# A change to a kernel

A Trainium2 kernel in raw Bass. Each change is traced through the code before it is run; then its result is given, and at the end why.

## The inputs

From the reference program:

~~~python
D_MODEL = 1024
BATCH = 1
SEQ = 1024
DEPTH = 1
D_MIX = D_MODEL
S5_WIDTH = D_MIX // 2
S5_GROUP = 16
S5_GROUPS = S5_WIDTH // S5_GROUP
S5_STATE = 64
S5_MAX_RE = -1e-4
DN_HEADS = 4
DN_HEAD_DIM = 128
DN_WIDTH = DN_HEADS * DN_HEAD_DIM
DN_CONV = 5
DN_CHUNK = 64
IN_COLS = S5_WIDTH + 4 * DN_WIDTH + 4 * DN_HEADS
N_EXPERT_GROUPS = 4
EXPERTS_PER_GROUP = 8
N_EXPERTS = N_EXPERT_GROUPS * EXPERTS_PER_GROUP
TOP_K = 2
D_EXPERT = 512
MOE_BLOCK = 128
NORM_EPS = 1e-6
kernel_name = 'hybrid_s5_gdn_hier_moe_encoder'
~~~

The reference program's inputs, by name, type and shape:

~~~text
x: float32 [1, 1024, 1024]
norm_mix: float32 [1, 1024]
w_in: float32 [1, 1024, 2576]
s5_lam_re: float32 [1, 2, 32, 64]
s5_lam_im: float32 [1, 2, 32, 64]
s5_log_dt: float32 [1, 2, 32]
s5_b_re: float32 [1, 2, 32, 64, 16]
s5_b_im: float32 [1, 2, 32, 64, 16]
s5_c_re: float32 [1, 2, 32, 16, 64]
s5_c_im: float32 [1, 2, 32, 16, 64]
s5_d: float32 [1, 512]
s5_w_glu: float32 [1, 512, 512]
s5_b_glu: float32 [1, 512]
gdn_conv_w: float32 [1, 5, 1536]
gdn_a_log: float32 [1, 2, 4]
gdn_dt_bias: float32 [1, 2, 4]
gdn_norm_w: float32 [1, 128]
w_out: float32 [1, 1024, 1024]
norm_ffn: float32 [1, 1024]
router_w_group: float32 [1, 1024, 4]
router_b_group: float32 [1, 4]
router_w_expert: float32 [1, 4, 1024, 8]
router_b_expert: float32 [1, 4, 8]
expert_w_gate: float32 [1, 32, 1024, 512]
expert_w_up: float32 [1, 32, 1024, 512]
expert_w_down: float32 [1, 32, 512, 1024]
norm_final: float32 [1024]
~~~

## The kernel

This version passes the check below. Parts that the changes do not touch are left out, as marked.

~~~python
from contextlib import ExitStack, contextmanager
import math
import concourse.bass as bass
from concourse import mybir
F32 = mybir.dt.float32
F32R = mybir.dt.float32r
I32 = mybir.dt.int32
U32 = mybir.dt.uint32
ALU = mybir.AluOpType
ACT = mybir.ActivationFunctionType
AX = mybir.AxisListType
P = 128
D = 1024
L = 1024
KT = D // P
TT = L // P
H = 4
# ... lines 18 to 21 left out
GC = 16
# ... lines 23 to 31 left out
DE = 512
# ... lines 33 to 36 left out
class Steps:
    def __init__(self, eng, sem):
        self.eng, self.sem, self.n = eng, sem, 0
    def __call__(self, ins):
        self.n += 1
        ins.then_inc(self.sem, 1)
        return self.n
    def done(self, n=None):
        self.eng.wait_ge(self.sem, self.n if n is None else n)
# ... lines 46 to 49 left out
    def sb(self, name, shape, dt=F32, side="left"):
        return self.stack.enter_context(self.nc.sbuf_tensor(name, shape, dt, side=side))
    def ps(self, name, shape, dt=F32):
        return self.stack.enter_context(self.nc.psum_tensor(name, shape, dt))
    def sem(self, name):
        self.sems.append(self.nc.alloc_semaphore(name))
        return self.sems[-1]
# ... lines 57 to 67 left out
    step = Steps(pool, made)
# ... lines 69 to 71 left out
    step(pool.affine_select(out=c["ident"][:], in_=one, compare_op=ALU.is_equal, fill=0.0, base=0,
                            pattern=[[1, P]], channel_multiplier=-1))
    step(pool.affine_select(out=c["upto"][0][:], in_=one, compare_op=ALU.is_ge, fill=0.0, base=0,
                            pattern=[[1, P]], channel_multiplier=-1))
    step(pool.affine_select(out=c["upto"][1][:], in_=one, compare_op=ALU.is_ge, fill=0.0, base=0,
                            pattern=[[-1, P]], channel_multiplier=1))
# ... lines 78 to 94 left out
    hT = core.sb("hT", [P, KT, L])
# ... lines 96 to 126 left out
    tr_ev = core.sem("rows_out")
# ... lines 128 to 171 left out
            def silu(j):
                act.wait_ge(cv, j + 1)
                if j >= 1:
                    act.wait_ge(tr, j)
                act.activation(act_t[:], acc[:, j % 2, :], ACT.Silu).then_inc(sl, 1)
# ... lines 177 to 332 left out
            def rows_out(j):
                dve.wait_ge(tr, j + 1)
                if j == 0:
                    dve.wait_ge(x_tr, 2 * KT)
                dve.tensor_copy(rows[j // 4][:, :, (j % 4) * P:(j % 4 + 1) * P],
                                tr_ps[:, j % 2].rearrange("p a (t n) -> p (a t) n", n=P)).then_inc(tr_ev, 1)
# ... lines 339 to 404 left out
        self.ld, self.v, self.s, self.m = (core.sem("gate_" + n) for n in ("ld", "dve", "act", "pe"))
# ... lines 406 to 412 left out
        self.step = step = Steps(dve, self.v)
# ... lines 414 to 421 left out
        step(dve.scalar_tensor_tensor(out=self.tb["g"][:], in0=t1[:], scalar=-1.0,
                                      in1=par[:, 1:2, :].broadcast_to([P, TT, 8]),
                                      op0=ALU.mult, op1=ALU.mult))
    def totals(self, dve):
        tb, step, bank = self.tb, self.step, self.bank
        dve.wait_ge(self.m, 1)
        step(dve.tensor_copy(tb["G"][:, :, 0:4], bank[:, 0:32].rearrange("p (t h) -> p t h", h=4)))
        step(dve.tensor_copy(tb["G"][:, :, 4:8], bank[:, 32:64].rearrange("p (t h) -> p t h", h=4)))
        step(dve.tensor_copy(self.t2[:], bank[:, 64:128].rearrange("p (t h) -> p t h", h=8)))
        step.done()
        step(dve.tensor_tensor(self.t3[:], self.t2[:], tb["G"][:], ALU.subtract))
# ... lines 433 to 479 left out
        for name, lv, at in steps:
            for d in range(2):
                yield name, lv, at, d
def delta_net(nc, core, c, a, out, tb, o_sum):
# ... lines 484 to 496 left out
    S = {n: [core.sem(f"dn_{n}{d}") for d in range(2)] for n in names}
# ... lines 498 to 508 left out
    with nc.Block() as block:
# ... lines 510 to 580 left out
        def _(dve):
# ... lines 582 to 586 left out
            for name, lv, t, d in delta_schedule():
# ... lines 588 to 591 left out
                    dve.tensor_tensor(e_b[d][:, 0], per_head(tb["G"], t, d), V[d][:], ALU.subtract
                                      ).then_inc(S["diff"][d], 1)
# ... lines 594 to 627 left out
                elif name == "new_state":
                    wait("av", d, t + 1)
                    wait("o_part", d, t + 1)
                    dst = o_sum[:, ch, :].rearrange("p (h n) -> p h n", h=H) if t < TT // 2 else tmp_b[d][:, 0]
# ... lines 632 to 709 left out
def s5_cooked(flat):
    parts, at = {}, 0
# ... lines 712 to 719 left out
class s5_discretised:
    def __init__(self, core, c, a, space, results, banks, dram):
        DJ = 2 * NP5
        self.c, self.a, self.banks, self.dram = c, a, banks, dram
        at = 0
# ... lines 725 to 731 left out
        self.raw = take(3 * P)[0:DJ].rearrange("p (i n) -> p i n", i=3)
# ... lines 733 to 736 left out
        self.tmp = results[:, COOKED_COLS:COOKED_COLS + DJ * GC]
        self.ld, self.v, self.acts, self.m, self.ev, self.spilled = (
            core.sem("s5d_" + n) for n in ("ld", "dve", "act", "pe", "c_out", "spilled"))
# ... lines 740 to 742 left out
    def loads(self, eng):
        a, ld = self.a, self.ld
# ... lines 745 to 760 left out
    def turn(self, pe):
# ... lines 762 to 793 left out
    def first(self, dve):
        self.step = Steps(dve, self.v)
# ... lines 796 to 798 left out
    def factors(self, dve):
        DJ, s, lam, step, made = 2 * NP5, self.s, self.lam, self.step, self.made
# ... lines 801 to 803 left out
        def ew(dst, x, y, op, mark=None, n=1):
# ... lines 805 to 819 left out
        step(STT(out=s[:, TH], in0=s[:, T1], scalar=-6.28125, in1=s[:, TH], op0=ALU.mult, op1=ALU.add))
        step.done()
        step(STT(out=s[:, TH], in0=s[:, T1], scalar=-(TWO_PI - 6.28125), in1=s[:, TH],
                 op0=ALU.mult, op1=ALU.add))
# ... lines 824 to 836 left out
        step(STT(out=s[:, EM], in0=s[:, TN], scalar=2.0, in1=s[:, T2], op0=ALU.mult, op1=ALU.mult))
# ... lines 838 to 841 left out
        step(STT(out=s[:, T1], in0=s[:, SH], scalar=-2.0, in1=s[:, SH], op0=ALU.mult, op1=ALU.mult))
# ... lines 843 to 867 left out
        tmp = self.tmp[:, 0:4 * DJ].rearrange("p (k n) -> p k n", k=4)
# ... lines 869 to 890 left out
        dve.tensor_scalar(out["npi"], out["pw"][:, 1], -1.0, None, ALU.mult).then_inc(made["cooked"], 1)
# ... lines 892 to 895 left out
        "M": core.sb("s5_M", [P, NG, P]),
# ... lines 897 to 899 left out
def s5_mixer(nc, core, c, a, cooked, cooked_ld, uT, yT, G, x1, wo, next_ld):
    tb, k5 = s5_tables(core, G, x1), s5_cooked(cooked[:])
    E, G, M = tb["E"], tb["G"], tb["M"]
# ... lines 903 to 908 left out
    tmp = [small[:, 0:2304], small[:, 2304:4608]]
# ... lines 910 to 914 left out
    ramp = core.sb("s5_ramp", [P, NC5])
# ... lines 916 to 918 left out
    dd = core.sb("s5_diag", [2 * GC, NP5, GC])
# ... lines 920 to 922 left out
    sg = free[:, 4 * L:6 * L].rearrange("p (k n) -> p k n", k=2)
    wg = free[:, 6 * L:8 * L].rearrange("p (k n) -> p k n", k=4)
    vps = core.ps("s5_v", [P, 2, 2, 2, NC5])
    tps = core.ps("s5_tps", [P, 4, 512])
    kps = core.ps("s5_kps", [P, 2, 512])
    yps = tps[:].rearrange("p (b h) (j n) -> p b h j n", b=2, j=4)
    names = ("ld vmm rot z scan back state ymm yout turned gelu glu gate out "
             "ramp bd0 bd E_made E_im E_turned E_out angles twiddle G0 G1 dve pool k_mm k_out kernel M dd").split()
    S = {n: core.sem("s5m_" + n) for n in names}
    cosv = tb["cos"].rearrange("p (d j) n -> p d j n", d=2)
    sinv = tb["sin"].rearrange("p (d j) n -> p d j n", d=2)
    def EB(ri):
# ... lines 935 to 937 left out
    def power(d, ri, lo, n, reverse):
        dj = slice(NP5 * d, NP5 * d + NP5)
# ... lines 940 to 945 left out
    def after(eng, step, dst, x, y, op, mark=None):
        step.done()
        ins = eng.tensor_tensor(dst, x, y, op)
        if mark is None:
            step(ins)
        else:
            ins.then_inc(S[mark], 1)
    def make_G(eng, step, d):
        dj = slice(NP5 * d, NP5 * d + NP5)
        pr, pi, npi = (power(d, ri, 0, 9, d == 1) for ri in range(3))
        cr, ci = along(k5["C"][:, 0, dj, :], 9), along(k5["C"][:, 1, dj, :], 9)
        gr, gn = G[:, 0, dj], G[:, 1, dj]
        t = tmp[d].rearrange("p (j k q) -> p j k q", j=NP5, k=9)
        after(eng, step, gr, cr, pr, ALU.mult)
        after(eng, step, t, ci, pi, ALU.mult)
        after(eng, step, gr, gr, t, ALU.subtract)
        after(eng, step, gn, cr, npi, ALU.mult)
        after(eng, step, t, ci, pr, ALU.mult)
        after(eng, step, gn, gn, t, ALU.subtract, f"G{d}")
    def E_factors(d):
        dj = slice(NP5 * d, NP5 * d + NP5)
        return (power(d, 0, 0, T5, d == 0), power(d, 1, 0, T5, d == 0),
                along(k5["B"][:, 0, dj, :], T5), along(k5["B"][:, 1, dj, :], T5))
    def E_term(x):
        return x.rearrange("p (j k q) -> p j k q", j=NP5, k=T5)
    def make_E_re(eng, step, d, t, mark=None):
        pr, pi, br, bi = E_factors(d)
        er, t = E_term(ysf[:, 0:2048]), E_term(t)
        after(eng, step, er, pr, br, ALU.mult)
        after(eng, step, t, pi, bi, ALU.mult)
        after(eng, step, er, er, t, ALU.subtract, mark)
    def make_E_im(eng, step, d, t, mark):
        pr, pi, br, bi = E_factors(d)
        ei, t = E_term(ysf[:, 2048:4096]), E_term(t)
        after(eng, step, ei, pr, bi, ALU.mult)
        after(eng, step, t, pi, br, ALU.mult)
        after(eng, step, ei, ei, t, ALU.add, mark)
    def load_M(eng, h):
        eng.wait_ge(S["kernel"], 1)
        with nc.allow_non_contiguous_dma(reason="rows of 512 bytes"):
            for t in range(T5):
# ... lines 987 to 989 left out
                ).then_inc(S["M"], 16)
    with nc.Block() as block:
# ... lines 992 to 1003 left out
        def _(pe):
# ... lines 1005 to 1015 left out
            def outputs(j):
# ... lines 1017 to 1019 left out
                for h in range(2):
                    g = 2 * j + h
                    dst = yps[:, (j // 4) % 2, h, j % 4, :]
                    rows = slice(NS * h, NS * h + NS)
                    pe.matmul(dst, uT[:, g, :], M[:, g, :], start=True, stop=False)
                    for d in range(2):
                        for ri in range(2):
                            mm = pe.matmul(dst, st[rows, j % 2, d, ri, :],
                                           G[rows, ri, NP5 * d + j, 1 - d:1 - d + T5, :]
                                           .rearrange("p k q -> p (k q)"),
                                           start=False, stop=d == 1 and ri == 1)
                mm.then_inc(S["ymm"], 1)
            for n in range(16):
                pe.wait_ge(S["E_made"], n // 8 + 1)
                if n == 8:
                    pe.wait_ge(S["E_im"], 1)
                if n >= 4:
                    pe.wait_ge(S["E_out"], n - 3)
                for x in range(4):
                    j, ri = (2 * n + x // 2) % NP5, x % 2
                    mm = pe.transpose(tps[:, n % 4, x * P:(x + 1) * P], EB(ri)[:, j, :], c["ident"][:])
                mm.then_inc(S["E_turned"], 1)
            pe.wait_ge(S["bd"], 3)
            pe.wait_ge(S["G0"], 1)
            pe.wait_ge(S["G1"], 1)
            for n in range(8):
                d, q = 1 - n // 4, n % 4
                if n >= 2:
                    pe.wait_ge(S["k_out"], n - 1)
                for x in range(4):
                    dj = NP5 * d + 4 * q + x
                    for ri in range(2):
                        mm = pe.matmul(kps[0:2 * GC, n % 2, x * P:(x + 1) * P], BD[:, ri, dj, :],
                                       G[:, ri, dj, d:d + T5, :].rearrange("p k q -> p (k q)"),
                                       start=ri == 0, stop=ri == 1)
                mm.then_inc(S["k_mm"], 1)
            pe.wait_ge(S["E_out"], 16)
            inputs(0)
            inputs(1)
            for j in range(NP5):
                if j + 2 < NP5:
                    inputs(j + 2)
                if j == 0:
                    pe.wait_ge(S["M"], 16 * 2 * T5)
# ... lines 1064 to 1075 left out
            pe.wait_ge(S["ld"], 32)
# ... lines 1077 to 1085 left out
        def _(dve):
            step = Steps(dve, S["dve"])
            step(dve.memset(half_pi[:], math.pi / 2))
            dve.wait_ge(cooked_ld, 16)
            make_E_re(dve, step, 0, tmp[0][:, 0:2048])
            make_E_im(dve, step, 0, tmp[0][:, 0:2048], "E_made")
            dve.wait_ge(S["E_made"], 1)
            dve.wait_ge(S["ramp"], 1)
            tau = k5["tau"].rearrange("p (j o) -> p j o", o=1).broadcast_to([P, 2 * NP5, NC5])
            rmp = ramp[:].rearrange("p (o n) -> p o n", o=1).broadcast_to([P, 2 * NP5, NC5])
            after(dve, step, tb["sin"], tau, rmp, ALU.mult)
            step.done()
            step(dve.tensor_scalar(tb["cos"], tb["sin"], MAGIC, MAGIC, ALU.add, ALU.subtract))
            after(dve, step, tb["sin"], tb["sin"], tb["cos"], ALU.subtract, "angles")
            dve.wait_ge(S["E_turned"], 8)
            make_E_re(dve, step, 1, tmp[0][:, 0:2048], "E_made")
            dve.wait_ge(S["E_made"], 2)
            dve.wait_ge(S["bd0"], 1)
            for h in range(2):
                rows = slice(NS * h, NS * h + NS)
                dve.tensor_copy(BD[rows, :, :, h * GC:(h + 1) * GC], k5["B"][rows]).then_inc(S["bd"], 1)
            dve.tensor_tensor(dm[:], c["ident"][0:2 * GC, 0:GC], c["ident"][0:2 * GC, GC:2 * GC], ALU.add
                              ).then_inc(S["bd"], 1)
            make_G(dve, step, 0)
            dve.wait_ge(S["bd"], 3)
            dve.wait_ge(S["dd"], 16)
            dve.tensor_tensor(dd[:], Dc[:].rearrange("p (j o) -> p j o", o=1).broadcast_to([2 * GC, NP5, GC]),
                              dm[:].rearrange("p (o q) -> p o q", o=1).broadcast_to([2 * GC, NP5, GC]), ALU.mult
                              ).then_inc(S["dd"], 1)
            dve.wait_ge(S["E_turned"], 16)
            for n in range(8):
                q = n % 4
                dve.wait_ge(S["k_mm"], n + 1)
                kp = kps[0:2 * GC, n % 2, :].rearrange("p (j k q) -> p j k q", j=4, k=T5)
                if n < 4:
                    dve.tensor_copy(KK[:, 4 * q:4 * q + 4, 0:T5, :], kp).then_inc(S["k_out"], 1)
                else:
                    step(dve.tensor_copy(KK[:, 4 * q:4 * q + 4, T5:KKn, :], kp[:, :, 1:T5, :]))
                    dve.wait_ge(S["k_out"], 4 + q)
                    mid = KK[:, 4 * q:4 * q + 4, T5 - 1, :]
                    dve.tensor_tensor(mid, mid, kp[:, :, 0, :], ALU.add).then_inc(S["k_out"], 1)
            dve.wait_ge(S["k_out"], 8)
            dve.wait_ge(S["dd"], 17)
            step.done()
            mid = KK[:, :, T5 - 1, :]
            dve.tensor_tensor(mid, mid, dd[:], ALU.add).then_inc(S["kernel"], 1)
            dve.wait_ge(S["twiddle"], 3)
            for slot in range(2):
                for ri in range(2):
                    dve.memset(st[:, slot, 0, ri, 0:1], 0.0).then_inc(S["out"], 1)
                    dve.memset(st[:, slot, 1, ri, NC5 - 1:NC5], 0.0).then_inc(S["out"], 1)
# ... lines 1137 to 1157 left out
            for m in range(4):
                dve.wait_ge(S["gate"], m + 1)
                dve.tensor_tensor(yT[:, m, :], yg[:, m, :], sg[:, m % 2, :], ALU.mult).then_inc(S["out"], 1)
        @block.gpsimd
        def _(pool):
            step = Steps(pool, S["pool"])
            pool.iota(ramp[:], [[1, NC5]], base=0, channel_multiplier=0,
                      allow_small_or_imprecise_dtypes=True).then_inc(S["ramp"], 1)
            pool.memset(BD[:], 0.0).then_inc(S["bd0"], 1)
            pool.wait_ge(cooked_ld, 16)
            make_G(pool, step, 1)
            pool.wait_ge(S["G1"], 1)
            pool.wait_ge(S["E_turned"], 8)
            make_E_im(pool, step, 1, tmp[1][:, 0:2048], "E_im")
            n = NC5 - 1
            for j in range(NP5):
                b = j % 2
                pool.wait_ge(S["scan"], 4 * (j + 1))
                if j:
# ... lines 1177 to 1184 left out
                pool.tensor_tensor(st[:, b, 0, 0, 1:], back[:, 0, 0, 0, 0:n], back[:, 1, 0, 1, 0:n],
                                   ALU.subtract).then_inc(S["state"], 1)
                pool.tensor_tensor(st[:, b, 0, 1, 1:], back[:, 0, 0, 1, 0:n], back[:, 1, 0, 0, 0:n],
                                   ALU.add).then_inc(S["state"], 1)
                pool.tensor_tensor(st[:, b, 1, 0, 0:n][:, ::-1], back[:, 0, 1, 0, 0:n], back[:, 1, 1, 1, 0:n],
                                   ALU.subtract).then_inc(S["state"], 1)
# ... lines 1191 to 1193 left out
        def _(act):
            def evacuate_E(d):
                for n in range(8 * d, 8 * d + 8):
                    act.wait_ge(S["E_turned"], n + 1)
                    act.activation(E[:, 2 * n:2 * n + 2].rearrange("p j r n -> p (j r n)"), tps[:, n % 4, :], ACT.Copy
                                   ).then_inc(S["E_out"], 1)
            evacuate_E(0)
            act.wait_ge(S["angles"], 1)
# ... lines 1202 to 1229 left out
def gated_norm(nc, core, c, a, o_sum, zs, ydn, s5_dram, cooked, cooked_ld):
# ... lines 1231 to 1236 left out
    ld, sqd, red, rtd, rsd, nrm, turned, out, gated = (core.sem("gn_" + n) for n in
# ... lines 1238 to 1287 left out
def out_projection(nc, core, c, a, ys5, ydn, x1, wo, sq, next_ld, logits, h_dram, filled):
# ... lines 1289 to 1295 left out
    hT = core.sb("h_turned", [P, 2, KT, P])
# ... lines 1297 to 1306 left out
    S = {n: core.sem("op_" + n) for n in names}
    store = [S["store0"], S["store1"]]
# ... lines 1309 to 1314 left out
    with nc.Block() as block:
# ... lines 1316 to 1335 left out
        def _(pe):
            def project(t):
                if t >= 2:
                    pe.wait_ge(S["x1"], t - 1)
                for half in range(2):
                    for k in range(KT):
# ... lines 1342 to 1345 left out
                        hi, lo = y_hi[:, t % 2, k, :], y_lo[:, t % 2, k, :]
                        w_hi, w_lo = piece(wo_hi, k, half), piece(wo_lo, k, half)
                        dst = mm_ps[:, t % 2, half, :]
# ... lines 1349 to 1458 left out
        "count": core.sb("block_count", [P, 1], I32),
# ... lines 1460 to 1462 left out
def router(nc, core, c, a, logits, rt, wg, wu, early):
# ... lines 1464 to 1481 left out
    slot = core.sb("r_slot", [P, 2, TT])
# ... lines 1483 to 1486 left out
    pg, v, s, m, hit = (core.sem("r_" + n) for n in "pool dve act pe hit".split())
# ... lines 1488 to 1493 left out
    with nc.Block() as block:
# ... lines 1495 to 1501 stand in the diff
            step(pool.iota(iota[:], [[1, P]], base=0, channel_multiplier=0, allow_small_or_imprecise_dtypes=True))
# ... lines 1503 to 1513 left out
        def _(pe):
            pe.wait_ge(s_ready[2], 1)
            pe.wait_ge(pg, 3)
            flat = both[:].rearrange("p t e -> p (t e)")
            pe.matmul(ps[:, 0, 0:TT * NEXP], strict[:], flat, start=True, stop=True)
            pe.matmul(ps[:, 1, 0:TT * NEXP], c["ones"][:], flat, start=True, stop=True).then_inc(m, 1)
# ... lines 1520 to 1524 left out
        def _(dve):
# ... lines 1526 to 1606 left out
            seq(lambda: dve.tensor_copy(rt["count"][:], blocks[:, 1, NEXP - 1:NEXP]))
            dve.wait_ge(m, 2)
# ... lines 1609 to 1621 stand in the diff
    u_ps = core.ps("up_mm", [P, 512])
# ... lines 1623 to 1631 stand in the diff
    w_up = a["expert_w_up"].rearrange("o e (p k) n -> p (o e) k n", k=KT)
# ... lines 1633 to 1638 stand in the diff
            with eng.If(q * 12 < count):
                with eng.Fori(0, 6) as r:
# ... lines 1641 to 1643 left out
    with nc.Block() as block:
        @block.sync
        def _(sp):
# ... lines 1647 to 1677 stand in the diff
            def gather(s, b, wait_idx):
                pool.tensor_copy(idx[:, s:s + 1], rt["slot_tok"][:, bass.ds(b, 1)]).then_inc(S["idx"], 1)
                pool.wait_ge(S["idx"], wait_idx)
                pool.sem_inc(S["turn"], 1)
                pool.indirect_dma_start(out=xg[:, s, :], out_offset=None, in_=h_dram,
                                        in_offset=bass.IndirectOffsetOnAxis(ap=idx[:, s:s + 1], axis=0)
                                        ).then_inc(gathered[s], 16)
            gather(0, 0, 1)
            with pairs(pool, count) as i:
                for s in range(2):
                    b = i * 2 + s
                    with pool.If(b < count):
                        pool.wait_ge(S["x_turned"], b + 1)
                        gather(1 - s, b + 1, b + 2)
            pool.wait_ge(gathered[0], 16 * (count // 2 + 1))
            pool.wait_ge(gathered[1], 16 * ((count + 1) // 2))
            pool.sem_inc(S["turn"], 1)
# ... lines 1695 to 1830 stand in the diff
    sq = core.sb("cb_sq", [P, D])
    nf = core.sb("norm_final_row", [P, D])
# ... lines 1833 to 1835 left out
    stored = [core.sem(f"cb_stored{s}") for s in range(2)]
    add, sqd, msd, rtd, rsd, res_s = (core.sem("cb_" + n) for n in "add sq ms rt rs res".split())
    out_rows = out.rearrange("b (t p) d -> p (b t) d", p=P)
    with nc.Block() as block:
# ... lines 1840 to 1849 left out
        def _(sp):
            sp.dma_start(nf[:], a["norm_final"].rearrange("(o n) -> o n", o=1).partition_broadcast(P)
                         ).then_inc(par, 16)
            for t in range(TT):
                sp.wait_ge(res_s, t + 1)
                sp.dma_start(out_rows[:, t, :], res[:, t % 2, :]).then_inc(stored[t % 2], 16)
            for s in range(2):
                sp.wait_ge(stored[s], 16 * TT // 2)
# ... lines 1858 to 1891 left out
def hybrid_encoder(nc, a, out):
# ... lines 1893 to 1895 left out
    with ExitStack() as whole:
        core = Core(nc, whole)
        c = constants(core)
        filled = core.sem("expert_rows_filled")
        with ExitStack() as late:
            lc = Core(nc, late)
            with ExitStack() as mixers:
                mc = Core(nc, mixers)
                with ExitStack() as pre:
                    pc = Core(nc, pre)
                    cooked_ld = pc.sem("s5_cooked_ld")
# ... lines 1907 to 1924 left out
                    G = gw[:].rearrange("p (i j k q) -> p i j k q", i=2, k=T5 + 1, q=GC)
# ... lines 1926 to 1928 left out
                    with ExitStack() as s:
                        s5_mixer(nc, Core(nc, s), c, a, cooked, cooked_ld, o["uT"], ys5, G, x1, wo, next_ld)
                with ExitStack() as s:
                    out_projection(nc, Core(nc, s), c, a, ys5, ydn, x1, wo, sq, next_ld, logits, h_dram, filled)
# ... lines 1933 to 1939 stand in the diff
                with ExitStack() as s:
                    experts(nc, Core(nc, s), c, a, rt, h_dram, y_dram, wg, wu, early)
# ... lines 1942 to 1947 left out
def kernel(**inputs):
# ... lines 1949 to 1961 left out
~~~

## The check

Each version is built for the chip and then run in the instruction-level simulator with its race detector on. The run must end, and the outputs must be finite and agree with the reference within bounds. A version can fail by a data race, a semaphore race, a deadlock, NaN or inf, wrong values, a read of memory that it has not written, or a refusal by the build. The simulator fills memory that was never written with NaN and refuses most reads of bytes that still belong to an earlier tile.

## Change 1, to the kernel above

~~~diff
--- before.py
+++ after.py
@@ -1495,7 +1495,7 @@
         @block.sync
         def _(sp):
             for w, name in ((wg, "expert_w_gate"), (wu, "expert_w_up")):
-                sp.dma_start(w[:, 0], a[name][0, 0].rearrange("(p k) n -> p k n", k=KT)).then_inc(early, 16)
+                sp.dma_start(w[:], a[name][0, 0].rearrange("(p k) n -> p k n", k=KT)).then_inc(early, 16)
         @block.gpsimd
         def _(pool):
             step = Steps(pool, pg)
@@ -1609,13 +1609,16 @@
             seq(lambda: dve.tensor_copy(rt["slot_tok"][:, 0:NB], ps[:, 2, 0:NB]))
 def experts(nc, core, c, a, rt, h_dram, y_dram, wg, wu, early):
     KD = DE // P
-    wd = core.sb("w_down", [P, 2, KD, D])
+    wd = core.sb("w_down", [P, KD, D])
     idx = core.sb("gather_idx", [P, 2], I32)
     xg = core.sb("gathered", [P, 2, D])
-    xT = core.sb("gathered_T", [P, 2, KT, P])
+    xT_hi, xT_lo = core.sb("gathered_T_hi", [P, KT, P], F32R), core.sb("gathered_T_lo", [P, KT, P], F32R)
     sg = core.sb("silu_gate", [P, DE])
     hid = core.sb("hidden", [P, DE])
-    wd_hi, wd_lo = core.sb("w_down_hi", [P, KD, D], F32R), core.sb("w_down_lo", [P, KD, D], F32R)
+    RING = 4
+    PIECE = KT * DE // 2
+    hi = core.sb("w_hi", [P, RING, PIECE], F32R)
+    lo = core.sb("w_lo", [P, RING, PIECE], F32R)
     hT_hi, hT_lo = core.sb("hidden_T_hi", [P, KD, P], F32R), core.sb("hidden_T_lo", [P, KD, P], F32R)
     y = core.sb("expert_out", [P, 2, D])
     g_ps = core.ps("gate_mm", [P, 512])
@@ -1623,9 +1626,10 @@
     x_ps = core.ps("x_turned", [P, 2, 512])
     h_ps = core.ps("h_turned_ps", [P, 512])
     y_ps = core.ps("down_mm", [P, 2, 512])
-    names = "gate_mm up_mm x_turned xT silu hid h_turned hT down_mm y_out idx turn w_hi w_lo".split()
+    names = ("piece_hi piece_lo piece_mm gate_mm up_mm x_turned xT_hi xT_lo silu hid h_turned hT_hi hT_lo down_mm "
+             "y_out idx turn").split()
     S = {n: core.sem("ex_" + n) for n in names}
-    ld = {n: [core.sem(f"ex_ld_{n}{s}") for s in range(2)] for n in "gud"}
+    ld = [core.sem(f"ex_ld{j}") for j in range(6)]
     gathered = [core.sem(f"ex_gathered{s}") for s in range(2)]
     stored = [core.sem(f"ex_stored{s}") for s in range(2)]
     w_gate = a["expert_w_gate"].rearrange("o e (p k) n -> p (o e) k n", k=KT)
@@ -1633,6 +1637,14 @@
     w_down = a["expert_w_down"].rearrange("o e (p k) n -> p (o e) k n", k=KD)
     y_blocks = y_dram.rearrange("(b p) d -> b p d", p=P)
     PAIRS = (MAXB + 1) // 2
+    def raw(j):
+        w, half = ((wg, wu, wd)[j // 2], j % 2)
+        n = (KD if j >= 4 else KT) // 2
+        return w[:, half * n:half * n + n, :]
+    def flat(j):
+        return raw(j).rearrange("p k n -> p (k n)")
+    def slot(s, j):
+        return (6 * s + j) % RING
     @contextmanager
     def pairs(eng, count):
         with eng.Fori(0, PAIRS // 6) as q:
@@ -1647,31 +1659,32 @@
             count = sp.value_load(rt["count"][0:1, 0:1], min_val=16, max_val=MAXB)
             def expert(b):
                 return sp.value_load(rt["block"][0:1, bass.ds(b, 1)], min_val=0, max_val=NEXP - 1)
-            def load_gate_up(b, s):
-                e = expert(b)
-                sp.wait_ge(S["up_mm"], b + 1)
-                sp.dma_start(wg[:, s], w_gate[:, bass.ds(e, 1)].rearrange("p o k n -> p (o k) n")
-                             ).then_inc(ld["g"][s], 16)
-                sp.dma_start(wu[:, s], w_up[:, bass.ds(e, 1)].rearrange("p o k n -> p (o k) n")
-                             ).then_inc(ld["u"][s], 16)
-            def load_down(b, s):
-                e = expert(b)
-                sp.wait_ge(S["down_mm"], b + 1)
-                sp.dma_start(wd[:, s], w_down[:, bass.ds(e, 1)].rearrange("p o k n -> p (o k) n")
-                             ).then_inc(ld["d"][s], 16)
+            def load(j, e):
+                w = (w_gate, w_up, w_down)[j // 2]
+                n = (KD if j >= 4 else KT) // 2
+                half = j % 2
+                sp.dma_start(raw(j), w[:, bass.ds(e, 1), half * n:half * n + n, :].rearrange("p o k n -> p (o k) n")
+                             ).then_inc(ld[j], 16)
             sp.wait_ge(early, 32)
             first = expert(0)
             with sp.If(first < 1):
-                sp.sem_inc(ld["g"][0], 16)
-                sp.sem_inc(ld["u"][0], 16)
+                for j in range(4):
+                    sp.sem_inc(ld[j], 16)
             with sp.If(first > 0):
-                load_gate_up(0, 0)
+                for j in range(4):
+                    load(j, first)
             with pairs(sp, count) as i:
                 for b, s in odd_and_even(i):
                     with sp.If(b < count):
-                        load_gate_up(b, s)
+                        e = expert(b)
+                        for j in range(4):
+                            sp.wait_ge(S["piece_lo"], b * 6 + (j - 5))
+                            load(j, e)
                     with sp.If(b < count + 1):
-                        load_down(b - 1, 1 - s)
+                        e = expert(b - 1)
+                        for j in (4, 5):
+                            sp.wait_ge(S["piece_lo"], b * 6 + (j - 5))
+                            load(j, e)
         @block.gpsimd
         def _(pool):
             count = pool.value_load(rt["count"][0:1, 0:1], min_val=16, max_val=MAXB)
@@ -1695,136 +1708,174 @@
         @block.tensor
         def _(pe):
             count = pe.value_load(rt["count"][0:1, 0:1], min_val=16, max_val=MAXB)
-            pe.sem_inc(S["up_mm"], 2)
-            pe.sem_inc(S["down_mm"], 2)
             def turn_rows(s):
                 for k in range(KT):
                     mm = pe.transpose(x_ps[:, k // 4, (k % 4) * P:(k % 4 + 1) * P], xg[:, s, k:D:KT],
                                       c["ident"][:])
                 mm.then_inc(S["x_turned"], 1)
-            def times_gate(s):
-                for k in range(KT):
-                    mm = pe.matmul(g_ps[:], xT[:, s, k, :], wg[:, s, k, :], start=k == 0, stop=k == KT - 1)
-                mm.then_inc(S["gate_mm"], 1)
-            def times_up(s):
-                for k in range(KT):
-                    mm = pe.matmul(u_ps[:], xT[:, s, k, :], wu[:, s, k, :], start=k == 0, stop=k == KT - 1)
-                mm.then_inc(S["up_mm"], 1)
+            def times_rows(dst, s, j, lo_count, mark):
+                pe.wait_ge(S["piece_lo"], lo_count)
+                at = slot(s, j)
+                for x in range(KT // 2):
+                    k = (j % 2) * (KT // 2) + x
+                    cols = slice(x * DE, x * DE + DE)
+                    pe.matmul(dst, xT_hi[:, k, :], hi[:, at, cols], start=k == 0, stop=False)
+                    pe.matmul(dst, xT_hi[:, k, :], lo[:, at, cols], start=False, stop=False)
+                    mm = pe.matmul(dst, xT_lo[:, k, :], hi[:, at, cols], start=False, stop=k == KT - 1)
+                mm.then_inc(S["piece_mm"], 1)
+                if mark:
+                    pe.sem_inc(S[mark], 1)
             def turn_hidden(b):
-                pe.wait_ge(S["hid"], b + 1)
+                pe.wait_ge(S["hid"], b)
                 for k in range(KD):
                     mm = pe.transpose(h_ps[:, k * P:(k + 1) * P], hid[:, k:DE:KD], c["ident"][:])
                 mm.then_inc(S["h_turned"], 1)
-            def times_down(b):
-                pe.wait_ge(S["hT"], b * 2)
-                pe.wait_ge(S["y_out"], b * 2)
-                for half in range(2):
-                    pe.wait_ge(S["w_lo"], b * 2 + half - 1)
-                    cols = slice(half * 512, half * 512 + 512)
-                    for k in range(KD):
-                        dst = y_ps[:, half, :]
-                        pe.matmul(dst, hT_hi[:, k, :], wd_hi[:, k, cols], start=k == 0, stop=False)
-                        pe.matmul(dst, hT_hi[:, k, :], wd_lo[:, k, cols], start=False, stop=False)
-                        mm = pe.matmul(dst, hT_lo[:, k, :], wd_hi[:, k, cols], start=False, stop=k == KD - 1)
-                mm.then_inc(S["down_mm"], 1)
+            def times_down(b, s):
+                pe.wait_ge(S["hT_lo"], b)
+                pe.wait_ge(S["y_out"], b)
+                for j in (4, 5):
+                    pe.wait_ge(S["piece_lo"], b * 6 + (j + 1))
+                    at = slot(s, j)
+                    for x in range(KD // 2):
+                        k = (j - 4) * (KD // 2) + x
+                        for half in range(2):
+                            cols = slice(x * D + half * 512, x * D + half * 512 + 512)
+                            dst = y_ps[:, half, :]
+                            pe.matmul(dst, hT_hi[:, k, :], hi[:, at, cols], start=k == 0, stop=False)
+                            pe.matmul(dst, hT_hi[:, k, :], lo[:, at, cols], start=False, stop=False)
+                            mm = pe.matmul(dst, hT_lo[:, k, :], hi[:, at, cols], start=False, stop=k == KD - 1)
+                    mm.then_inc(S["piece_mm"], 1)
             pe.wait_ge(gathered[0], 16)
             turn_rows(0)
-            pe.wait_ge(ld["g"][0], 16)
-            pe.wait_ge(S["xT"], 1)
-            times_gate(0)
-            pe.wait_ge(ld["u"][0], 16)
-            times_up(0)
+            pe.wait_ge(S["xT_lo"], 1)
+            for j in range(4):
+                times_rows((g_ps, u_ps)[j // 2][:], 0, j, j + 1, None)
+            pe.wait_ge(S["piece_mm"], 4)
+            pe.sem_inc(S["piece_mm"], 2)
             pe.wait_ge(gathered[1], 16)
             turn_rows(1)
             with pairs(pe, count) as i:
                 for b, s in odd_and_even(i):
                     with pe.If(b < count):
-                        pe.wait_ge(ld["g"][s], i * 16 + (16 if s else 32))
-                        pe.wait_ge(S["xT"], b + 1)
-                        pe.wait_ge(S["silu"], b + 1)
-                        times_gate(s)
+                        pe.wait_ge(S["xT_lo"], b + 1)
+                        pe.wait_ge(S["silu"], b)
+                        times_rows(g_ps[:], s, 0, b * 6 + 1, None)
+                        times_rows(g_ps[:], s, 1, b * 6 + 2, None)
                         turn_hidden(b)
-                        pe.wait_ge(ld["u"][s], i * 16 + (16 if s else 32))
-                        times_up(s)
+                        times_rows(u_ps[:], s, 2, b * 6 + 3, None)
+                        times_rows(u_ps[:], s, 3, b * 6 + 4, None)
                         pe.wait_ge(gathered[1 - s], i * 16 + 32)
                         turn_rows(1 - s)
-                        times_down(b)
+                        times_down(b, s)
                     with pe.If(b == count):
                         turn_hidden(b)
-                        times_down(b)
+                        times_down(b, s)
         @block.scalar
         def _(act):
             count = act.value_load(rt["count"][0:1, 0:1], min_val=16, max_val=MAXB)
-            act.sem_inc(S["silu"], 1)
-            act.sem_inc(S["y_out"], 2)
+            act.sem_inc(S["y_out"], 1)
             for s in range(2):
                 act.sem_inc(stored[s], 16)
-            def rows_out(s):
-                act.activation(xT[:, s].rearrange("p k n -> p (k n)"), x_ps[:].rearrange("p a n -> p (a n)"),
-                               ACT.Copy).then_inc(S["xT"], 1)
-            def split_down(b, s, i):
-                act.wait_ge(ld["d"][s], i * 16 + 16)
-                act.wait_ge(S["down_mm"], b + 1)
-                for half in range(2):
-                    cols = slice(half * 512, half * 512 + 512)
-                    act.activation(wd_hi[:, :, cols], wd[:, s, :, cols], ACT.Copy).then_inc(S["w_hi"], 1)
-            def store(b, s, i):
-                act.wait_ge(S["down_mm"], b + 2)
-                act.wait_ge(stored[s], i * 16 + 16)
-                act.activation(y[:, s, 0:512], y_ps[:, 0, :], ACT.Copy).then_inc(S["y_out"], 1)
-                act.wait_ge(S["y_out"], b * 2 + 2)
-                act.dma_start(y_blocks[bass.ds(b - 1, 1)].rearrange("o p d -> p (o d)"), y[:, s, :]
-                              ).then_inc(stored[s], 16)
-            act.wait_ge(S["x_turned"], 1)
+            def rows_out(b):
+                act.wait_ge(S["x_turned"], b + 1)
+                act.activation(xT_hi[:].rearrange("p k n -> p (k n)"), x_ps[:].rearrange("p a n -> p (a n)"),
+                               ACT.Copy).then_inc(S["xT_hi"], 1)
+            def split(s, j, loaded, mm_count):
+                act.wait_ge(ld[j], loaded)
+                if mm_count is not None:
+                    act.wait_ge(S["piece_mm"], mm_count)
+                act.activation(hi[:, slot(s, j), :], flat(j), ACT.Copy).then_inc(S["piece_hi"], 1)
+            def silu(mm_count):
+                act.wait_ge(S["piece_mm"], mm_count)
+                act.activation(sg[:], g_ps[:], ACT.Silu).then_inc(S["silu"], 1)
             rows_out(0)
-            act.wait_ge(S["gate_mm"], 1)
-            act.activation(sg[:], g_ps[:], ACT.Silu).then_inc(S["silu"], 1)
-            act.wait_ge(S["x_turned"], 2)
+            for j in range(4):
+                split(0, j, 16, None)
+            silu(2)
+            act.wait_ge(S["piece_hi"], 4)
+            act.sem_inc(S["piece_hi"], 2)
+            split(1, 0, 32, 3)
+            split(1, 1, 32, 4)
             rows_out(1)
+            split(1, 2, 32, 5)
+            split(1, 3, 32, 6)
             with pairs(act, count) as i:
                 for b, s in odd_and_even(i):
                     with act.If(b < count + 1):
-                        split_down(b, 1 - s, i)
+                        for j in (4, 5):
+                            split(s, j, b * 16, b * 6 + (j - 3))
                     with act.If(b < count):
-                        act.wait_ge(S["gate_mm"], b + 1)
-                        act.wait_ge(S["hid"], b + 1)
-                        act.activation(sg[:], g_ps[:], ACT.Silu).then_inc(S["silu"], 1)
-                        act.wait_ge(S["x_turned"], b + 2)
-                        rows_out(1 - s)
+                        act.wait_ge(S["hid"], b)
+                        silu(b * 6 + 2)
                     with act.If(b < count + 1):
-                        store(b, 1 - s, i)
+                        act.wait_ge(S["h_turned"], b)
+                        act.activation(hT_hi[:].rearrange("p k n -> p (k n)"), h_ps[:], ACT.Copy
+                                       ).then_inc(S["hT_hi"], 1)
+                    with act.If(b + 1 < count):
+                        split(1 - s, 0, b * 16 + 32, b * 6 + 3)
+                        split(1 - s, 1, b * 16 + 32, b * 6 + 4)
+                    with act.If(b < count):
+                        rows_out(b + 1)
+                    with act.If(b + 1 < count):
+                        split(1 - s, 2, b * 16 + 32, b * 6 + 5)
+                        split(1 - s, 3, b * 16 + 32, b * 6 + 6)
+                    with act.If(b < count + 1):
+                        act.wait_ge(S["piece_mm"], b * 6 + 6)
+                        act.wait_ge(stored[1 - s], i * 16 + 16)
+                        act.activation(y[:, 1 - s, :], y_ps[:].rearrange("p a n -> p (a n)"), ACT.Copy
+                                       ).then_inc(S["y_out"], 1)
+                        act.wait_ge(S["y_out"], b + 1)
+                        act.dma_start(y_blocks[bass.ds(b - 1, 1)].rearrange("o p d -> p (o d)"), y[:, 1 - s, :]
+                                      ).then_inc(stored[1 - s], 16)
             act.wait_ge(stored[0], 16 * ((count + 1) // 2) + 16)
             act.wait_ge(stored[1], 16 * (count // 2) + 16)
             act.activation(sg[:, 0:1], c["ones"][:, 0:1], ACT.Copy)
         @block.vector
         def _(dve):
             count = dve.value_load(rt["count"][0:1, 0:1], min_val=16, max_val=MAXB)
-            dve.sem_inc(S["hid"], 1)
-            dve.wait_ge(S["up_mm"], 3)
-            dve.wait_ge(S["silu"], 2)
-            dve.tensor_tensor(hid[:], sg[:], u_ps[:], ALU.mult).then_inc(S["hid"], 1)
+            def rest(s, j, n):
+                dve.wait_ge(S["piece_hi"], n)
+                at = slot(s, j)
+                dve.tensor_tensor(lo[:, at, :], flat(j), hi[:, at, :].bitcast(F32), ALU.subtract
+                                  ).then_inc(S["piece_lo"], 1)
+            def rows_rest(b):
+                dve.wait_ge(S["xT_hi"], b + 1)
+                dve.tensor_tensor(xT_lo[:].rearrange("p k n -> p (k n)"), x_ps[:].rearrange("p a n -> p (a n)"),
+                                  xT_hi[:].rearrange("p k n -> p (k n)").bitcast(F32), ALU.subtract
+                                  ).then_inc(S["xT_lo"], 1)
+            def hidden(b, mm_count):
+                dve.wait_ge(S["piece_mm"], mm_count)
+                dve.wait_ge(S["silu"], b + 1)
+                dve.tensor_tensor(hid[:], sg[:], u_ps[:], ALU.mult).then_inc(S["hid"], 1)
+            rows_rest(0)
+            for j in range(4):
+                rest(0, j, j + 1)
+            dve.wait_ge(S["piece_lo"], 4)
+            dve.sem_inc(S["piece_lo"], 2)
+            rest(1, 0, 7)
+            rest(1, 1, 8)
+            hidden(0, 4)
+            rows_rest(1)
+            rest(1, 2, 9)
+            rest(1, 3, 10)
             with pairs(dve, count) as i:
                 for b, s in odd_and_even(i):
                     with dve.If(b < count + 1):
-                        dve.wait_ge(S["h_turned"], b)
-                        dve.wait_ge(S["down_mm"], b + 1)
-                        hi, lo = (x[:].rearrange("p k n -> p (k n)") for x in (hT_hi, hT_lo))
-                        dve.tensor_copy(hi, h_ps[:]).then_inc(S["hT"], 1)
-                        dve.wait_ge(S["hT"], b * 2 - 1)
-                        dve.tensor_tensor(lo, h_ps[:], hi.bitcast(F32), ALU.subtract).then_inc(S["hT"], 1)
-                        for half in range(2):
-                            cols = slice(half * 512, half * 512 + 512)
-                            dve.wait_ge(S["w_hi"], b * 2 + half - 1)
-                            dve.tensor_tensor(wd_lo[:, :, cols], wd[:, 1 - s, :, cols],
-                                              wd_hi[:, :, cols].bitcast(F32), ALU.subtract).then_inc(S["w_lo"], 1)
+                        for j in (4, 5):
+                            rest(s, j, b * 6 + (j + 1))
+                        dve.wait_ge(S["hT_hi"], b)
+                        dve.tensor_tensor(hT_lo[:].rearrange("p k n -> p (k n)"), h_ps[:],
+                                          hT_hi[:].rearrange("p k n -> p (k n)").bitcast(F32), ALU.subtract
+                                          ).then_inc(S["hT_lo"], 1)
+                    with dve.If(b + 1 < count):
+                        rest(1 - s, 0, b * 6 + 7)
+                        rest(1 - s, 1, b * 6 + 8)
                     with dve.If(b < count):
-                        dve.wait_ge(S["up_mm"], b + 3)
-                        dve.wait_ge(S["silu"], b + 2)
-                        dve.tensor_tensor(hid[:], sg[:], u_ps[:], ALU.mult).then_inc(S["hid"], 1)
-                    with dve.If(b < count + 1):
-                        dve.wait_ge(S["down_mm"], b + 2)
-                        dve.wait_ge(stored[1 - s], i * 16 + 16)
-                        dve.tensor_copy(y[:, 1 - s, 512:], y_ps[:, 1, :]).then_inc(S["y_out"], 1)
+                        hidden(b, b * 6 + 4)
+                        rows_rest(b + 1)
+                    with dve.If(b + 1 < count):
+                        rest(1 - s, 2, b * 6 + 9)
+                        rest(1 - s, 3, b * 6 + 10)
 def combine(nc, core, c, a, x1, rt, y_dram, out):
     rows = core.sb("expert_rows", [P, 4, 2, D])
     res = core.sb("result", [P, 2, D])
@@ -1933,7 +1984,7 @@
             rt = router_tables(lc)
             with ExitStack() as moe:
                 ec = Core(nc, moe)
-                wg, wu = ec.sb("w_gate", [P, 2, KT, DE]), ec.sb("w_up", [P, 2, KT, DE])
+                wg, wu = ec.sb("w_gate", [P, KT, DE]), ec.sb("w_up", [P, KT, DE])
                 early = ec.sem("expert_0_ld")
                 with ExitStack() as s:
                     router(nc, Core(nc, s), c, a, logits, rt, wg, wu, early)
~~~

### Trace

1. Hunks in order.
 - Router: `w[:, 0]` becomes `w[:]`, because `wg` and `wu` lose their slot dimension.
 - Buffers: `wd` [P,4,1024]; `xT` becomes `xT_hi`/`xT_lo`; `wd_hi`/`wd_lo` become rings `hi`/`lo` [P,4,2048] in F32R.
 - Semaphores: `piece_hi`, `piece_lo`, `piece_mm`, `xT_hi`, `xT_lo`, `hT_hi`, `hT_lo`, and `ld[0..5]`. Helpers: `raw`, `flat`, `slot`.
 - SP: half-matrix loads, gated by `piece_lo`.
 - PE: three matmuls per k for gate and up; six pieces per trip; initial increments rewritten.
 - Act: `split`, `silu`, `rows_out`, the `hT_hi` copy, and the whole `y` store.
 - DVE: `rest`, `rows_rest`, `hidden`, `hT_lo`.
 - Caller: `wg`, `wu` are [P,KT,DE].

2. Space and shapes. The changed buffers were wd 32 KiB, xT 8, wd_hi/lo 32, and wg/wu 64, which is 136 KiB per partition. They are now 16 + 8 + 64 + 32 = 120 KiB. The total shrinks. `PIECE` = 8*512/2 = 2048. A down half is 2*1024 = 2048, so `flat(j)` has the size of a ring slot in both cases. `w[:]` matches the [P,8,512] source.

3. Ring numbering. Is `slot(s, j) = (6*s + j) % 4` consistent with a running piece number n = 6b+j? 6b mod 4 is 0 for even b and 2 for odd b, so it is n mod 4. Reusing a slot needs piece n-4 to be consumed, so `piece_mm` must be at least n-3. Piece 6 waits for 3 and piece 7 for 4. In the loop, j=4 waits for `b*6 + (j - 3)` = 6b+1 = n-3, and piece 6(b+1) waits for 6b+3. All of them match the ring as long as every piece number is really counted.

4. Start. PE does pieces 0..3, waits for `piece_mm` 4, then `pe.sem_inc(S["piece_mm"], 2)` gives 6. Act does the same for `piece_hi` and DVE for `piece_lo`. The wait before each jump orders it behind the completions, so the threshold 5 can only be met by the jump. The counts of the missing pieces 4 and 5 of trip 0 are thus supplied by hand.

5. Loads. For b=1, SP waits for `piece_lo` at least 1+j, which is the low part of piece j taken from `wg` or `wu`. For j=4,5 it waits for 5 and 6, met by the jump. For b=2, j=4 it waits for 11. DVE gives 7, 8, 9, 10 for pieces of trip 1 and 11 in the loop. So each overwrite follows both readers, since `rest` itself follows `piece_hi`. Two loads on one `ld[j]` are never in flight together. Thresholds: `ld[0..3]` for expert b+1 is 16(b+2) = `b * 16 + 32`; `ld[4]` in trip b is 16b. Both agree.

6. Trip b=1, s=1. Act: `split(1,4,16,7)` needs `piece_mm` 7. PE: `xT_lo` at least 2, `silu` at least 1, then `times_rows(...,0,7)` gives `piece_mm` 7, and piece 1 gives 8. Act's split of piece 10 into slot 2 then follows the use of piece 6. `turn_hidden(1)` waits for `hid` 1, given by `hidden(0, 4)`. Pieces 8 and 9 give `piece_mm` 10. `turn_rows(0)` gives `x_turned` 3. `times_down` waits for `hT_lo` 1, `y_out` 1 (act's initial increment), and `piece_lo` 11 and 12. It ends with `piece_mm` 12. Act copies `y` after 12. The trip closes.

7. Overwrites in a middle trip. Can `xT_hi` be replaced while PE reads it? `rows_out(b + 1)` waits for `x_turned` b+2, made by a transpose issued after those matmuls, and the Trainium skill's TensorE page states that MATMULs complete in program order. `h_ps` is rewritten after `hT_lo` b was waited for. `g_ps` is guarded by `silu` b, `u_ps` by `hid` b through `turn_hidden(b)`, and `y_ps` by `y_out` b. `sg` is guarded by `act.wait_ge(S["hid"], b)`. The act and DVE reads of `x_ps` and `h_ps` are chained by `xT_hi` and `hT_hi`, so no bank is touched by two engines at once.

8. Operand rules. Act and DVE may read PSUM and write SBUF; each DVE subtract has one PSUM input or none. The rings are F32R and are read back through `.bitcast(F32)`. The matmul pairs are F32R on both sides. Nothing here stands out as a refusal.

9. Last trips, with count = 16 as an example. Before b=15 `piece_mm` is 6 + 14*6 = 90. Trip b=15 (`b < count`) adds 4 from `times_rows` and 2 from `times_down`, so it stands at 96. In trip 15 act and DVE skip the splits of expert 16, because `b + 1 < count` is 16 < 16, false. `piece_hi` and `piece_lo` also stand at 96: 90 + 4 (splits of expert 15, made in trip 14) brings them to 94, and the two down pieces of trip 15 bring them to 96.

10. Trip b=16. Does anything supply the counts of pieces 96..99, as the start did for 4 and 5? Act enters `with act.If(b < count + 1)` and runs `split(s, 4, 256, 97)`. `ld[4]` reaches 256, since SP's `b < count + 1` loads expert 15 (its `piece_lo` wait is 95, met). Then `act.wait_ge(S["piece_mm"], 97)`. PE is in `with pe.If(b == count)`, whose body is only `turn_hidden(b)` and `times_down(b, s)`, with no `times_rows` and no `sem_inc`. `turn_hidden(16)` passes with `hid` 16. `times_down` waits for `hT_lo` at least 16.

11. Who gives `hT_lo` 16? DVE in trip 16 first runs `rest(s, 4, 101)`, which waits for `piece_hi` 101 while it is 96. Act, the only incrementer of `piece_hi`, is held at `piece_mm` 97. PE, the only incrementer of `piece_mm`, is held at `hT_lo`. The three wait on each other. Even past that, PE asks for `piece_lo` 6*16+5 = 101, and only 2 more low pieces would be made, giving 98. For general count the thresholds are 6count+1 and 6count+5, against totals of 6count, so no count between 16 and MAXB escapes.

12. Could the left-out lines 1641 to 1643 rescue it? They are at the trip enumeration. The old `b == count` branch shows that the trip b=count is reached, and a missing trip would leave the last store out and `stored` short, which also never ends: `act.wait_ge(stored[0], 16 * ((count + 1) // 2) + 16)` needs every block stored.

13. Weighing. No race or refusal was found earlier in the path. The skipped pieces of the tail trip are counted in the thresholds but by no increment, and this is met on every schedule. The forecast is a hang in the last trip of the expert loop, with act at `piece_mm`, DVE at `piece_hi` and PE at `hT_lo`.

Verdict before the run: it deadlocks (chance of passing: 3 in 100).

### Result

The version deadlocked.

~~~text
DeadlockException: Deadlock detected!
simulate(): machine quiescent with 7 timeline(s) still parked — deadlock:
  Core 0: PE waits for DVE, DVE waits for ACT, ACT waits for PE.
  The program has branches, so an instruction said to be still to come may never run.
  Core 0: PE is stuck at I-9103 (EventSemaphore, just before kernel.py:1744): ex_hT_lo (Sem114) is 32 and must be >= 33. DVE I-9683 (TensorTensor, kernel.py:1867) adds 1 on each pass of its loop, and DVE is stuck in that loop at I-9677; 1 more instruction would add to it.
  Core 0: DVE is stuck at I-9677 (TensorTensor, kernel.py:1839): ex_piece_hi (Sem103) is 198 and must be >= 203. ACT I-9385 (Activation, kernel.py:1787) adds 1 on each pass of its loop, and ACT is stuck in that loop at I-9385; 11 more instructions would add to it.
  Core 0: ACT is stuck at I-9385 (Activation, kernel.py:1787): ex_piece_mm (Sem104) is 198 and must be >= 199. PE I-8997 (Matmult, kernel.py:1724) adds 1 on each pass of its loop, and PE is stuck in that loop at I-9103; 15 more instructions would add to it.
  Core 0: SP is stuck at I-9810 (EventSemaphore): barrier_Pool_Activation_PE_DVE_SP_release (Sem97) is 0 and must be >= 1. PL I-9813 (EventSemaphore, just before kernel.py:59) would add 4, but comes 1 instruction after I-9812, where PL is stuck; 5 more instructions would add to it.
  ... the rest is left out
~~~

## Trying a fix

Steps 10 and 11 found this circular wait. The message has trip 33: ACT needs `ex_piece_mm` 199 and DVE `ex_piece_hi` 203, both 198; PE needs `ex_hT_lo` 33, at 32. Each counter, `piece_lo` included, lacks four, to be added by its own engine after 6*b.

~~~diff
--- before.py
+++ after.py
@@ -1769,4 +1769,6 @@
                         times_down(b, s)
                     with pe.If(b == count):
+                        pe.wait_ge(S["piece_mm"], b * 6)
+                        pe.sem_inc(S["piece_mm"], 4)
                         turn_hidden(b)
                         times_down(b, s)
@@ -1802,4 +1804,7 @@
             with pairs(act, count) as i:
                 for b, s in odd_and_even(i):
+                    with act.If(b == count):
+                        act.wait_ge(S["piece_hi"], b * 6)
+                        act.sem_inc(S["piece_hi"], 4)
                     with act.If(b < count + 1):
                         for j in (4, 5):
@@ -1861,4 +1866,7 @@
             with pairs(dve, count) as i:
                 for b, s in odd_and_even(i):
+                    with dve.If(b == count):
+                        dve.wait_ge(S["piece_lo"], b * 6)
+                        dve.sem_inc(S["piece_lo"], 4)
                     with dve.If(b < count + 1):
                         for j in (4, 5):
~~~

In trip 33 each counter goes from 198 to 202, and the two down pieces take it to 204, which meets 199, 203 and the `y` copy's wait for 204. Each jump follows its engine's completed increments, so no earlier wait is met too soon, and all ring slots are free. SP asks `piece_lo` for at most 198. No buffer grows. The remaining risk is a race or wrong value that the hang hid. Chance of passing: 87 in 100.

The patched version passed the check.

The run ends with outputs within bounds, so the three jumps together supply the missing counts, and no race that the hang hid appears. No jump was tested alone, and the patched version was not run on a chip. The patch cures the fault and keeps the ring and the split pieces. In the tail trip each of the three engines now first waits for its own pieces up to `b * 6`.

## Why change 1 failed

The rule comes from the code: a threshold that no reachable increment can meet hangs on every schedule, so a trip that skips numbered pieces has to raise their counters all the same, or wait for thresholds that leave those pieces out.

Before the change the down weights had counters of their own, `w_hi`, `w_lo` and `down_mm`, which counted no gate or up pieces.

A chip would hang too; the Trainium skill's page on debugging hangs names unsatisfiable semaphore waits as a cause.

The trace in hindsight. The forecast was right. Steps 9 to 11 decided it and hold: the message shows for b = 33 the arithmetic that they did for a count of 16. Step 12 rested partly on the left-out lines 1641 to 1643, and argued from the `stored` waits that the tail trip is reached; the stuck instructions confirm it. The `stored[0]` wait that it quotes does not need every block, as it says: it counts the even blocks only, and the `stored[1]` wait counts the odd ones. The two together need every block stored. The patched version passes with the space, ring reuse and operand rules of steps 2 to 8 left as they were.

To carry over. When separate counters are merged into one running piece number with thresholds such as `b * 6 + k`, add up every increment in the tail trip that skips some pieces, on each engine, as well as in the first trips.
